# A change to a kernel

A Trainium2 kernel in raw Bass. Each change is traced through the code before it is run; then its result is given, and at the end why.

## The inputs

From the reference program:

~~~python
D_MODEL = 1024
BATCH = 1
SEQ = 1024
DEPTH = 1
DEC_BATCH = 8
DEC_SEQ = 1
PAST_LEN = 1024
PAGE_SIZE = 128
MIX_W = D_MODEL
LRU_W = MIX_W // 2
LRU_BLOCKS = 8
LRU_BW = LRU_W // LRU_BLOCKS
CONV_W = 4
LRU_C = 8.0
N_HEADS = 8
HEAD_DIM = (MIX_W - LRU_W) // N_HEADS
ATT_W = N_HEADS * HEAD_DIM
N_KV_HEADS = 2
KV_GROUP = N_HEADS // N_KV_HEADS
ROT_DIM = HEAD_DIM // 4
ROPE_THETA = 500000.0
IDX_HEADS = 4
IDX_DIM = 64
TOPK_MAX = 256
Q_BLOCK = 128
D_FF = -(-8 * D_MODEL // (3 * 256)) * 256
EPS = 1e-6
IN_SIZES = (LRU_W, LRU_W, ATT_W, N_KV_HEADS * HEAD_DIM, N_KV_HEADS * HEAD_DIM,
            IDX_HEADS * IDX_DIM, IDX_DIM, IDX_HEADS)
IN_W = sum(IN_SIZES)
kernel_name = 'hymba_rglru_dsa_decode_step'
~~~

The reference program's inputs, by name, type and shape:

~~~text
x_prompt: float32 [1, 1024, 1024]
x_sample: float32 [8, 1, 1024]
cache_k: float32 [1, 80, 128, 2, 64]
cache_v: float32 [1, 80, 128, 2, 64]
cache_ik: float32 [1, 80, 128, 64]
state_h: float32 [1, 8, 512]
state_conv: float32 [1, 8, 3, 512]
page_table: int32 [8, 8]
c_prompt: float32 [1, 1024]
c_sample: float32 [8, 1024]
ada_w: float32 [1, 1024, 6144]
ada_b: float32 [1, 6144]
ln1_g: float32 [1, 1024]
w_in: float32 [1, 1024, 2116]
conv_w: float32 [1, 4, 512]
conv_b: float32 [1, 512]
lru_wa: float32 [1, 8, 64, 64]
lru_ba: float32 [1, 512]
lru_wx: float32 [1, 8, 64, 64]
lru_bx: float32 [1, 512]
lru_lambda: float32 [1, 512]
q_norm_g: float32 [1, 64]
k_norm_g: float32 [1, 64]
gn_lru_g: float32 [1, 512]
gn_att_g: float32 [1, 512]
w_out: float32 [1, 1024, 1024]
ln2_g: float32 [1, 1024]
w_gate: float32 [1, 1024, 2816]
w_up: float32 [1, 1024, 2816]
w_down: float32 [1, 2816, 1024]
~~~

## The kernel

This version passes the check below. Parts that the changes do not touch are left out, as marked.

~~~python
from contextlib import ExitStack
import numpy as np
import concourse.bass as bass
from concourse import mybir
P = 128
ALU = mybir.AluOpType
ACT = mybir.ActivationFunctionType
AX = mybir.AxisListType
F32 = mybir.dt.float32
F32R = mybir.dt.float32r
BF16 = mybir.dt.bfloat16
I32 = mybir.dt.int32
D = 1024
KD = D // P
T = 1024
NB = 8
NTOK = T + NB
NCH = 3
CW = NTOK // NCH
TAIL = CW - NB
# ... lines 21 to 23 left out
LT = LRU // P
# ... lines 25 to 31 left out
PG = 8
NPOOL = 80
NKEY = PG * P + 1
# ... lines 35 to 51 left out
NPAIR = NB // 2
# ... lines 53 to 61 left out
SLOTS = 3
U_ALL = U_FFN + FB * UPB
S_OFF = {}
_o = 0
for _i in range(FIRST_SEL, NTT):
    S_OFF[_i] = _o
    _o += P * (_i + 1)
S_DEC = _o
S_ALL = _o + NKEY
SEL = [(i, P, P * (i + 1), S_OFF[i]) for i in range(FIRST_SEL, NTT)] + [(NTT, NB, NKEY, S_DEC)]
NSEL = len(SEL)
SEL_ACT = 4
KEY_BITS = 32
def score_banks(i, g):
# ... lines 76 to 84 stand in the diff
ADA = 12
ADA_1 = 4
ADA_ORDER = (2, 3, 0, 1) + tuple(range(4, ADA))
HT = T // 2
ACT_NORM = (1, 4, 6)
NG = NTT * NKV
AHEAD = 2
NLG = (AHEAD + 1) * GRP
def tile_of(n):
    return n // NKV
def first_item(n):
    return 2 + key_count(n) + min(n + 1, NG - 2)
def q_item(n):
    return n if n < 2 else 2 + key_count(n - 2) + (n - 2)
# ... lines 99 to 106 left out
def unit_bit(u):
    return UNIT_BIT[u]
# ... lines 109 to 112 left out
def build(nc, a, o):
    ctx = ExitStack()
    with ctx:
        def sb(name, shape, dt=F32):
            return ctx.enter_context(nc.sbuf_tensor(name, shape, dt))
        def sem(name):
            return ctx.enter_context(nc.semaphore(name))
# ... lines 120 to 130 left out
        nsp = sb("nsp", [P, 4, LT])
# ... lines 132 to 134 left out
        keyK = sb("keyK", [P, NSEL], I32)
        keyC = sb("keyC", [P, NSEL], I32)
        keyXs = [sb(f"keyX{i}", [P, NSEL], I32) for i in range(2)]
        keyX = keyXs[0]
        keyM = sb("keyM", [P, NSEL], I32)
        keep = sb("keep", [P, NSEL], I32)
        keyN = sb("keyN", [P, NSEL], I32)
        keyL = sb("keyL", [P, 2, NSEL], I32)
        negb = sb("negb", [P, 1])
        cnt = sb("cnt", [P, NSEL])
# ... lines 145 to 156 left out
        RH, RP = base, base + 2 * KD * NTOK * 4
        size = 2 * KD * NTOK * 4 + 146688 + 1024
        ctx.enter_context(nc.sbuf_tensor("arena", [P, size // 4], F32))
        def at(name, shape, off, dt=F32):
            return nc.alloc_sbuf_tensor_at(name, shape, dt, offset=off)
        A_X = RP + 27328
        hH = at("hH", [P, KD, NTOK], RH, F32R)
        hL = at("hL", [P, KD, NTOK], RH + KD * NTOK * 4, F32R)
        xin = at("xin", [P, NTT, D], RH)
# ... lines 166 to 169 left out
        xhat = at("xhat", [P, KD, NTOK], RH)
        adaS = [at("ada_scale", [P, KD, 1024], RP), at("ada_shift", [P, KD, 1024], RH + KD * NTOK * 4)]
# ... lines 172 to 204 left out
        IPG = RP + 130304
        ipg = [at(f"ipg{i}", [P, PG, P], IPG + 4096 * i) for i in range(NPAIR)]
        ikb = [at(f"ikb{i}", [P, PG * P], RP + 8192 if i == 0 else IPG + 4096 * (i - 1)) for i in range(NPAIR)]
        reld = at("reld", [32, PG * P], IPG)
        sqh = [at(f"squares{j}", [P, ALLT, (h1 - h0) * HD], off) for j, ((h0, h1), off) in
               enumerate(zip(PHASE_HEADS, (IPG, IPG + 4608, Q5 + 16576)))]
        rth = [at(f"rotary{j}", [P, 4, ALLT * (h1 - h0) * HALF], off) for j, ((h0, h1), off) in
               enumerate(zip(PHASE_HEADS, (IPG + 13824, IPG, Q5 + 25792)))]
        bits = at("bits", [P, 62], RP + 15872, I32)
        bounds = at("bounds", [P, NSEL], RP + 16128)
        junk = at("junk", [P, S_ALL], RP + 27648, BF16)
        eqb = at("eqb", [P, NKEY], RP + 29760)
        preb = at("preb", [P, NKEY], RP + 33920)
        xr = at("xr", [P, LT, NTOK + 3], Q5)
        gel = at("gel", [P, LT, NTOK], Q5 + 16576)
        adb = at("adb", [P, KD, 512], IPG)
        mrowb = [at(f"mrowb{i}", [P, 256], off) for i, off in enumerate((RP + 38304, RP + 146688))]
        kT = at("kT", [P, NKV, 2, T], RH, F32R)
        stk = at("stk", [P, NH, 2, HD], RH + 16384)
        qT = at("qT", [P, NLG, P], RH + 20480, F32R)
        lg = [at(f"lg{i}", [P, T], off) for i, off in
              enumerate([RH + 26624 + 4096 * i for i in range(9)] + [RP + 27648, RP + 31744, RING + 32768])]
        pT = [at(f"pT{i}", [P, GRP * P], Q5 + 2048 * i) for i in range(4)]
# ... lines 228 to 234 stand in the diff
        vpg = [at(f"vpg{i}", [P, PG, P], off) for i, off in
               enumerate([Q5 + 8192, Q5 + 12288, Q5, Q5 + 4096] + [IPG + 4096 * i for i in range(4)])]
        kbT = [at(f"kbT{i}", [P, NKEY], RP + 39744 + 4160 * i) for i in range(2)]
        dlg = at("dlg", [64, NKEY], RP + 48064)
        dpT = at("dpT", [P, PG * 64 + 32], RP + 52192)
        qb = at("qb", [P, NB, 72], RP + 54368)
        knew = at("knew", [P, NB], RP + 56672)
        ptl = at("ptl", [NB, 96], RP + 56704)
        ddg = at("ddg", [64, 64], RP + 57088)
        pvS = at("pvS", [P, 2 * P], RP + 57344)
        gsq = at("gsq", [P, KD, NTOK], RH)
        nr = [at("nr0", [P, NTOK], RP + 22976), at("nr1", [P, NTOK], RP + 18432)]
        gss = at("gss", [P, LT, NB], Q5 + 14880)
        sqs = at("sqs", [P, KD, NB], Q5 + 15008)
        dgg = [at(f"dgg{g}", [P, ALLT, P], RH + 33024 + 16512 * g) for g in range(2)]
        mixH = at("mixH", [P, KD, NTOK], RH, F32R)
        mixL = at("mixL", [P, KD, NTOK], RH + KD * NTOK * 4, F32R)
        h2H = at("h2H", [P, KD, NTOK], RH, F32R)
        h2L = at("h2L", [P, KD, NTOK], RH + KD * NTOK * 4, F32R)
# ... lines 254 to 261 left out
        yo = [at(f"yo{i}", [P, D], RH + 4096 * i) for i in range(ALLT)]
        ps = ctx.enter_context(nc.psum_tensor("ps", [P, 8, 512], F32))
        spill = nc.dram_tensor("x_feature_major", (P, KD, NTOK), F32).ap()
        def wide(b):
            return ps[:, b:b + 3, 0:CW]
        def cols(ap):
            return ap.rearrange("p (c n) -> p c n", c=NCH)
# ... lines 269 to 273 left out
        s_ada = [sem(f"ada_loaded{i}") for i in range(ADA_1)]
# ... lines 275 to 277 left out
        s_nsp = sem("softplus_ready")
        s_adp = sem("ada_product")
        s_row = sem("ada_row_evacuated")
        s_modk = sem("ada_columns")
# ... lines 282 to 320 left out
        s_ivp = [sem(f"index_then_v_pages_loaded{i}") for i in range(NPAIR)]
# ... lines 322 to 326 left out
        s_diq = sem("decode_index_query")
        s_diw = sem("decode_index_query_laid_out")
        s_dnk = sem("decode_new_key_product")
        s_dnr = sem("decode_new_key_relu")
        s_dsc = sem("decode_scores")
        s_thr = sem("threshold_ready")
        s_sgn = sem("signs_summed")
        s_kept = sem("kept_keys_marked")
        s_sel = sem("selection_done")
        s_wr = [sem(f"unit_loaded{i}") for i in range(SLOTS)]
        s_wH = sem("unit_high")
        s_wL = sem("unit_low")
        s_un = sem("unit_used")
        s_lev = sem("lru_evacuated")
# ... lines 341 to 347 stand in the diff
        s_lt = sem("lasts_transposed")
        s_lte = sem("lasts_evacuated")
        s_kl = sem("k_low")
        s_kt = sem("k_transposed")
# ... lines 352 to 358 stand in the diff
        s_pn = sem("probs_scaled")
        s_bt = sem("bank_transposed")
        s_bte = sem("bank_evacuated")
        s_pv = sem("key_block_mixed")
        s_hd = sem("heads_placed")
        s_dqt = sem("decode_q_transposed")
        s_dqe = sem("decode_q_evacuated")
        s_dkt = sem("decode_keys_transposed")
        s_dke = sem("decode_keys_evacuated")
        s_dlg = sem("decode_logits")
        s_dmx = sem("decode_max")
        s_dex = sem("decode_exp")
        s_dpn = sem("decode_probs")
        s_dpt = sem("decode_probs_transposed")
# ... lines 373 to 415 left out
        def _(sp):
# ... lines 417 to 443 left out
            def index_pages(b):
                for g in range(PG):
                    page = sp.value_load(pt_sb[0:1, b * PG + g:b * PG + g + 1], min_val=0, max_val=NPOOL - 1)
                    sp.dma_start(ipg[b // 2][:, g, (b % 2) * HD:(b % 2 + 1) * HD],
                                 a["cache_ik"][0][bass.ds(page, 1), :, :].rearrange("a s d -> (a s) d")
                                 ).then_inc(s_ivp[b // 2], 16)
# ... lines 450 to 481 left out
            def load_ada(j):
                if j > ADA_1:
# ... lines 484 to 495 left out
            load_ada(ADA_1)
            for u in range(SLOTS, 6):
                load_lru(u)
            load_ada(ADA_1 + 1)
            load_lru(6)
            load_ada(ADA_1 + 2)
            load_lru(7)
            for j in range(ADA_1 + 3, ADA):
                load_ada(j)
            def pages(dst, name, ready, b):
                for g in range(PG):
                    page = sp.value_load(pt_sb[0:1, b * PG + g:b * PG + g + 1], min_val=0, max_val=NPOOL - 1)
                    sp.dma_start(dst[b][:, g, :],
                                 a[name][0][bass.ds(page, 1)].rearrange("a s k d -> (a s) (k d)")
                                 ).then_inc(ready, 16)
            sp.wait_ge(s_qkr, 1)
            sp.dma_start(o["k_prompt"][0, 0].rearrange("(t p) k d -> p t (k d)", p=P),
                         qk[:, 0:NTT, NH * HD:QK]).then_inc(s_kvst, 16)
# ... lines 514 to 520 stand in the diff
                pages(kpg, "cache_k", s_pg, b)
            for b in (4, 5):
                pages(vpg, "cache_v", s_ivp[b // 2], b)
            def load_out(g):
                n = g % KD
                load_unit(U_OUT + g, out_src[:, :, n * P:(n + 1) * P])
            for g in range(SLOTS):
                sp.wait_ge(s_dkt, g + 1)
                load_out(g)
            sp.wait_ge(s_hd, NG)
            sp.dma_start(xT[:, 0:3, :], spill[:, 0:3, :]).then_inc(s_spill, 16)
            for b in range(2, 4):
                pages(vpg, "cache_v", s_ivp[b // 2], b)
            for g in range(SLOTS, 6):
# ... lines 535 to 577 left out
        def _(pool):
# ... lines 579 to 584 left out
            z_, acc_, z2 = sp2[:, 1, :], sp2[:, 2, :], nsp[:, 2, :]
# ... lines 586 to 597 left out
            pool.tensor_tensor(acc_, acc_, nsp[:, 3, :], ALU.add)
            pool.drain()
            pool.tensor_scalar(nsp[:, 0, :], acc_, -C_LRU, None, ALU.mult)
            pool.tensor_scalar(nsp[:, 1, :], acc_, C_LRU, None, ALU.mult)
            pool.drain().then_inc(s_nsp, 1)
# ... lines 603 to 659 left out
            def conv(c):
                acc, tmp, new = gel[:, 2, :], gel[:, 3, :], xr[:, c, 3:3 + NTOK]
# ... lines 662 to 664 left out
                pool.tensor_copy(lasts[:, 36 + c:48:4], xr[:, c, T:T + 3])
                pool.tensor_copy(lasts[:, 48 + c:80:4], xr[:, c, 3 + T:3 + NTOK])
                pool.tensor_scalar(acc[:, 0:T], xr[:, c, 0:T], cw[0], vec[:, V_CB + c:V_CB + c + 1], ALU.mult, ALU.add)
                pool.tensor_scalar(acc[:, T:NTOK], cst[:, :, 0, c], cw[0], vec[:, V_CB + c:V_CB + c + 1],
                                   ALU.mult, ALU.add)
                for i in range(1, 3):
                    pool.tensor_scalar(tmp[:, 0:T], xr[:, c, i:i + T], cw[i], None, ALU.mult)
# ... lines 672 to 691 left out
            pool.memset(xr[:, :, 0:3], 0.0)
# ... lines 693 to 716 left out
        def _(act):
            A = nc.scalar.activation
            act.wait_ge(s_c, 16 * 3)
            A(c_si[:], c_in[:], ACT.Silu).then_inc(s_csi, 1)
            act.wait_ge(s_clr, 1)
            A(sqj[0:NB, :], xs_in[:], ACT.Square, accum_out=ssq[0:NB, NTT:ALLT])
            act.drain()
            for i in range(NTT):
                act.wait_ge(s_x[i], 16)
                A(sqj[:], xin[:, i, :], ACT.Square, accum_out=ssq[:, i:i + 1])
# ... lines 727 to 729 left out
            A(ssq[:], ssq[:], ACT.Sqrt).then_inc(s_rt, 1)
            act.wait_ge(s_mte, 3)
            A(sp2[:, 0, :], sp2[:, 0, :], ACT.Exp, scale=-1.0).then_inc(s_exl, 1)
            def ada_row(j, rows):
                act.wait_ge(s_adp, j + 1)
                if j >= 2:
                    act.wait_ge(s_modk, j - 1)
# ... lines 737 to 748 left out
            def normed_high(m):
                hf, k = m // KD, m % KD
                tok = slice(hf * HT, (hf + 1) * HT)
                if k in ACT_NORM:
                    if m >= 4:
                        act.wait_ge(s_l, m - 2)
                    A(tt[m % 4][:], xhat[:, k, tok], ACT.Identity, bias=mod[:, k, 0:1], scale=g1p[:, k, 0:1])
# ... lines 756 to 775 left out
            def scores_relu(i, h0=0, h1=IH):
                w = P * (i + 1)
                for h in range(h0, h1):
# ... lines 779 to 783 left out
                    A(relu[g % 2][:, 0:w], ps[:, b0:b1, :].rearrange("p b n -> p (b n)")[:, 0:w],
# ... lines 785 to 808 left out
            A(nkey[:], ps[0:32, 6, 0:1], ACT.Relu).then_inc(s_dnr, 1)
# ... lines 810 to 823 left out
            A(reld[:], ps[0:32, 6:8, :].rearrange("p b n -> p (b n)"), ACT.Relu).then_inc(s_dir, 1)
# ... lines 825 to 841 left out
            def signs(r):
                act.wait_ge(s_thr, r + 1)
                for n in range(SEL_ACT, NSEL):
                    i, m, w, off = SEL[n]
                    ins = A(junk[0:m, off:off + w], score[0:m, off:off + w], ACT.Sign, scale=-1.0,
                            bias=keyXs[r % 2][0:m, n:n + 1].bitcast(F32), accum_out=cnt[0:m, n:n + 1])
                act.drain().then_inc(s_sgn, 1)
            def unit_evac(u):
                act.wait_ge(s_un, u + 1)
                if u >= 1:
                    act.wait_ge(s_modk, ADA_1 + u)
                bank = 3 * ((u + 1) % 2)
                if u < LT:
                    nc.scalar.copy(cols(xr[:, u, 3:3 + NTOK]), wide(bank))
                else:
                    if u == LT + 2:
                        act.wait_ge(s_xc, LT)
                    A(cols(gel[:, u - LT, :]), wide(bank), ACT.Gelu_apprx_tanh)
                for q in range(4 if u >= 1 else 0):
                    g = 4 * ADA_ORDER[ADA_1 + u - 1] + q
                    A(mod[:, g, :], ps[:, bank + 2, CW + q * 9:CW + q * 9 + 9], ACT.Identity,
# ... lines 863 to 865 left out
            for r in range(KEY_BITS):
# ... lines 867 to 870 left out
                for j, (h0, h1) in enumerate(PHASE_HEADS):
                    if r == PHASE_BIT[j] + 1:
                        act.wait_ge(s_qv, j + 1)
                        A(rstd[:, :, h0:h1], rstd[:, :, h0:h1], ACT.Sqrt).then_inc(s_qr, 1)
                for u in range(NU_LRU):
                    if unit_bit(u) == r:
                        unit_evac(u)
                    if u >= SLOTS and high_bit(u) == r:
                        high(u)
            for u in range(NU_LRU):
                if unit_bit(u) >= KEY_BITS:
                    unit_evac(u)
                    if u + SLOTS < NU_LRU:
                        high(u + SLOTS)
            def gates(c):
                act.wait_ge(s_gp, 2 * c + 1)
                A(cols(ga[c][:]), wide(0), ACT.Sigmoid, bias=vec[:, V_BA + c:V_BA + c + 1]).then_inc(s_gs, 1)
# ... lines 888 to 894 stand in the diff
                               ps[:, 6 + i % 2, :].rearrange("p (k t) -> p k t", k=NKV)).then_inc(s_kte, 1)
            def converted(n):
                i, m, w, off = SEL[n]
# ... lines 898 to 918 stand in the diff
                else:
                    act.wait_ge(s_bt, q_item(2 * i - 1) + 1)
                nc.scalar.copy(stk[:, :, 0, :].bitcast(F32R),
                               qk[:, i, 0:NH * HD].rearrange("p (h d) -> p h d", h=NH)).then_inc(s_qs, 1)
            def q_evac(n):
                act.wait_ge(s_bt, q_item(n) + 1)
                if n > AHEAD:
                    act.wait_ge(s_lg, GRP * (n - AHEAD))
                s = n % (AHEAD + 1)
                nc.scalar.copy(qT[:, GRP * s:GRP * (s + 1), :],
                               ps[:, 4 + q_item(n) % 2, :].rearrange("p (h t) -> p h t", h=GRP)).then_inc(s_bte, 1)
            def exponential(g):
                act.wait_ge(s_lm, g + 1)
                buf = lg[g % NLG][:, 0:P * (tile_of(g // GRP) + 1)]
                A(buf, buf, ACT.Exp, bias=nb[:, g % NLG:g % NLG + 1], scale=-1.0,
                  accum_out=psum_r[:, g % NLG:g % NLG + 1]).then_inc(s_ex, 1)
            def probs_out(n, step):
                item, kb = first_item(n) + step, key_count(n) + step
                act.wait_ge(s_bt, item + 1)
# ... lines 938 to 947 stand in the diff
                exponential(g)
            for n in range(NG):
                i, new = tile_of(n), n + AHEAD
                if new < NG:
                    q_evac(new)
                    if new % NKV == 1 and tile_of(new) + 1 < NTT:
                        q_high(tile_of(new) + 1)
                for step in range(max(GRP + 1, i + 1)):
                    if step <= i:
                        probs_out(n, step)
                    if new < NG and 1 <= step <= GRP:
                        exponential(GRP * new + step - 1)
                if n in CONVERT_AT:
                    converted(2 + CONVERT_AT.index(n))
            def group_square(n):
                if n < LT:
                    A(gsq[:, n, :], gel[:, n, :], ACT.Square).then_inc(s_gsq, 1)
                else:
                    A(gsq[:, n, 0:T].rearrange("p (t n) -> p t n", t=NTT), attT[:, 0:NTT, n - LT, :],
                      ACT.Square).then_inc(s_gsq, 1)
# ... lines 968 to 976 left out
            def group_root(n):
                act.wait_ge(s_gv, n + 1)
                r = (rstd[:, :, 0:2], nr[1][:, T:NTOK])[n]
                A(r, r, ACT.Sqrt).then_inc(s_gr, 1)
# ... lines 981 to 993 left out
            def squared(g):
# ... lines 995 to 1000 left out
                elif g >= 2 * KD + 2:
                    act.wait_ge(s_st2, g - 2 * KD + 1)
                dst = sum2[c][:, 0:w] if n == 0 and c < 2 else nsq[g % 2][:, 0:w]
                A(dst, xT[:, n, t0:t0 + w], ACT.Square).then_inc(s_sq2, 1)
            def root2(c):
                t0, w = OUT_CHUNKS[c]
                act.wait_ge(s_v2, c + 1)
                A(nr2[:, t0:t0 + w], nr2[:, t0:t0 + w], ACT.Sqrt).then_inc(s_r2, 1)
            def normed2_high(c, d):
                t0, w = OUT_CHUNKS[c][0], OUT_PROMPT[c]
                act.wait_ge(s_t2, KD * c + d + 1)
                A(h2H[:, d, t0:t0 + w], n2[d % 2][:, 0:w], ACT.Identity,
# ... lines 1013 to 1040 left out
            A(dlg[:], dlg[:], ACT.Exp, bias=dsm[:, 1:2], scale=SCALE, accum_out=dsm[:, 2:3]).then_inc(s_dex, 1)
# ... lines 1042 to 1060 left out
            A(gss[:], attT[:, NTT, :, 0:NB], ACT.Square).then_inc(s_gsq, 1)
# ... lines 1062 to 1081 left out
            for d in range(KD):
                t0, w = OUT_CHUNKS[2][0], OUT_PROMPT[2]
                act.wait_ge(s_t2, 2 * KD + d + 2)
                A(h2H[:, d, t0:t0 + w], n2[d % 2][:, 0:w], ACT.Identity,
# ... lines 1086 to 1096 left out
            def gate_act(f, par, b, i=None):
# ... lines 1098 to 1101 left out
                A(cols(sg[:]), wide(0), ACT.Silu).then_inc(s_sg, 1)
# ... lines 1103 to 1142 left out
        def _(dve):
            V = nc.vector
            def stt(out, in0, scalar, in1, op0, op1):
                return V.scalar_tensor_tensor(out=out, in0=in0, scalar=scalar, in1=in1, op0=op0, op1=op1)
# ... lines 1147 to 1167 left out
            stt(sp2[:, 0, :], lam, -1.0, lam, ALU.mult, ALU.max).then_inc(s_mte, 1)
            V.tensor_scalar(nsp[:, 3, :], lam, -1.0, 0.0, ALU.mult, ALU.max)
# ... lines 1170 to 1188 left out
            def modulation(g0, bank, ready):
                dve.wait_ge(s_modk, ready)
# ... lines 1191 to 1205 left out
            modulation(0, 7, ADA_1)
# ... lines 1207 to 1229 left out
            V.memset(cnt[:], 0.0)
# ... lines 1231 to 1256 left out
            def scores_added(i, sc):
                w = P * (i + 1)
                for h in range(IH):
# ... lines 1260 to 1262 left out
                    if h == 0:
                        V.tensor_scalar(sc, relu[g % 2][:, 0:w], iw, None, ALU.mult).then_inc(s_sa, 1)
                    else:
                        stt(sc, relu[g % 2][:, 0:w], iw, sc, ALU.mult, ALU.add).then_inc(s_sa, 1)
# ... lines 1267 to 1275 left out
            for n in range(SEL_ACT, NSEL):
# ... lines 1277 to 1305 left out
            for i in range(4, NTT):
                sc = score[:, S_OFF[i]:S_OFF[i] + P * (i + 1)]
                scores_added(i, sc)
                V.tensor_tensor(sc[:, P * i:P * (i + 1)], sc[:, P * i:P * (i + 1)], caus, ALU.add)
# ... lines 1310 to 1315 left out
            def count(op, thr, n0=0, n1=NSEL):
                for n in range(n0, n1):
                    i, m, w, off = SEL[n]
                    V.tensor_scalar(junk[0:m, off:off + w], score[0:m, off:off + w], thr[0:m, n:n + 1].bitcast(F32), 0.0,
                                    op, ALU.add, accum_out=cnt[0:m, n:n + 1])
            def candidates(r):
# ... lines 1322 to 1326 left out
                else:
                    for n, dst in enumerate((dropped[:], raised)):
                        bit = flips[:, 2 * r - 2 + n:2 * r - 1 + n].to_broadcast([P, NSEL])
# ... lines 1330 to 1336 left out
            limit, flips = ps[:, 7, 440:440 + NSEL], ps[:, 7, 448:510].bitcast(I32)
            raised = ps[:, 7, 432:432 + NSEL].bitcast(I32)
# ... lines 1339 to 1342 left out
            def ada_row_late(j):
                dve.wait_ge(s_adp, j + 1)
                dve.wait_ge(s_modk, j)
                for h in range(2):
                    V.tensor_copy(mrowb[h][:], ps[:, 6, 256 * h:256 * h + 256])
                dve.drain().then_inc(s_row, 1)
            for r in range(KEY_BITS):
                candidates(r)
                count(ALU.is_ge, keyXs[r % 2], 0, SEL_ACT)
                dve.drain()
                V.tensor_tensor(keep[:, 0:SEL_ACT], cnt[:, 0:SEL_ACT], limit[:, 0:SEL_ACT], ALU.is_ge)
                for j, (h0, h1) in enumerate(PHASE_HEADS):
                    root = rstd[:, :, h0:h1]
                    if r == PHASE_BIT[j]:
                        dve.wait_ge(s_qsq, j + 1)
                        V.tensor_reduce(root, sqh[j][:].rearrange("p t (h d) -> p t h d", d=HD), AX.X, ALU.add)
                        dve.drain()
                        V.tensor_scalar(root, root, 1.0 / HD, EPS, ALU.mult, ALU.add)
                        dve.drain().then_inc(s_qv, 1)
                    elif r == PHASE_BIT[j] + 2:
                        dve.wait_ge(s_qr, j + 1)
                        V.reciprocal(root, root)
                        dve.drain().then_inc(s_qi, 1)
                for u in range(LT + 1):
                    if unit_bit(u) + 1 == r:
                        ada_row_late(ADA_1 + u)
                dve.wait_ge(s_sgn, r + 1)
                V.tensor_tensor(keep[:, SEL_ACT:], limit[:, SEL_ACT:], cnt[:, SEL_ACT:], ALU.is_ge)
                dve.drain()
                V.copy_predicated(keyXs[(r + 1) % 2][:], keep[:], raised).then_inc(s_thr, 1)
                dve.drain()
            V.tensor_scalar(keyM[:], keyX[:], 31, -2147483648, ALU.arith_shift_right, ALU.bitwise_or)
# ... lines 1375 to 1381 stand in the diff
            V.tensor_scalar(keyL[:, 0, :], keyL[:, 0, :], 1, None, ALU.add)
            dve.drain()
            V.tensor_scalar(keyN[:], keyL[:, 0, :], 16, None, ALU.arith_shift_right)
            dve.drain()
            V.tensor_tensor(keyL[:, 1, :], keyL[:, 1, :], keyN[:], ALU.add)
            V.tensor_scalar(keyL[:, 0, :], keyL[:, 0, :], 65535, None, ALU.bitwise_and)
            dve.drain()
            V.tensor_scalar(keyL[:, 1, :], keyL[:, 1, :], 16, None, ALU.logical_shift_left)
            dve.drain()
            V.tensor_tensor(keyC[:], keyL[:, 1, :], keyL[:, 0, :], ALU.bitwise_or)
            dve.drain()
# ... lines 1393 to 1398 stand in the diff
            dve.drain()
            V.copy_predicated(keyK[:, SEL_ACT:], keep[:, SEL_ACT:], keyC[:, SEL_ACT:])
            dve.drain()
            top_mask(keyK)
            V.tensor_tensor(keyX[:], keyK[:], keyM[:], ALU.bitwise_xor)
            dve.drain()
            V.tensor_scalar(keyN[:], keyX[:], 0x7FFFFFFF, None, ALU.bitwise_and)
            V.memset(keyC[:], 0)
            dve.drain()
            V.tensor_scalar(keep[:], keyN[:], float(1 << 23), None, ALU.is_lt)
            dve.drain()
            V.copy_predicated(keyX[:], keep[:], keyC[:])
            dve.drain()
            count(ALU.is_gt, keyX)
            dve.drain()
# ... lines 1414 to 1432 stand in the diff
                V.tensor_tensor(kT[:, :, 1, keys], ps[:, 6 + i % 2, :].rearrange("p (k t) -> p k t", k=NKV),
                                kT[:, :, 0, keys].bitcast(F32), ALU.subtract).then_inc(s_kl, 1)
# ... lines 1435 to 1473 stand in the diff
                V.tensor_tensor_scan(h[:, 0:T], a[:, 0:T], h[:, 0:T], 0.0, ALU.mult, ALU.add)
                dve.drain()
                V.tensor_tensor(h[:, T:NTOK], h[:, T:NTOK], a[:, T:NTOK], ALU.add)
                V.tensor_copy(lasts[:, c:c + 1], h[:, T - 1:T])
                dve.drain()
                V.tensor_copy(lasts[:, 4 + c:36:4], h[:, T:NTOK])
                V.tensor_tensor(gel[:, c, :], gel[:, c, :], h[:], ALU.mult)
                dve.drain().then_inc(s_lh, 1)
                if c == LT - 1:
                    V.tensor_copy(vnew[:], vt[0:NB, NTT, :])
            def q_low(i):
                dve.wait_ge(s_qs, i + 1)
                V.tensor_tensor(stk[:, :, 1, :].bitcast(F32R),
# ... lines 1487 to 1498 left out
                bias = score[:, S_OFF[i]:S_OFF[i] + w] if i >= FIRST_SEL else cmask[:, 2 * P - w:]
                src = ps[:, 2 * (g % 2):2 * (g % 2) + 2, :].rearrange("p b n -> p (b n)")[:, 0:w]
                V.tensor_tensor_reduce(lg[g % NLG][:, 0:w], src, bias, -SCALE, 3.0e38, ALU.add, ALU.min,
                                       accum_out=nb[:, g % NLG:g % NLG + 1]).then_inc(s_lm, 1)
            def inverse(n):
                s = GRP * (n % (AHEAD + 1))
                dve.wait_ge(s_ex, GRP * (n + 1))
                V.reciprocal(pinv[:, s:s + GRP], psum_r[:, s:s + GRP])
            def scaled_probs(g):
                buf = lg[g % NLG][:, 0:P * (tile_of(g // GRP) + 1)]
                V.tensor_scalar(buf, buf, pinv[:, g % NLG:g % NLG + 1], None, ALU.mult).then_inc(s_pn, 1)
            def place(n):
                i, kv = n // NKV, n % NKV
# ... lines 1512 to 1518 stand in the diff
            dve.wait_ge(s_kvst, 96)
            inverse(0)
            dve.drain()
            for h in range(GRP):
                scaled_probs(h)
            for n in range(NG):
                new = n + AHEAD
                if n + 1 < NG:
                    inverse(n + 1)
                    dve.drain()
                for step in range(GRP):
                    if new < NG:
                        masked(GRP * new + step)
                    if n + 1 < NG:
                        scaled_probs(GRP * (n + 1) + step)
                    if step == 1 and n >= 1:
# ... lines 1535 to 1542 stand in the diff
            V.memset(qb[:], 0.0)
            dve.drain()
            dq = ps[:, 7, 0:32].rearrange("p (c b) -> p c b", c=4)
            for c in range(4):
                for par in range(2):
                    h, kv = 2 * c + par, c // 2
                    V.tensor_copy(qb[kv * 64:(kv + 1) * 64, :, h], dq[par * 64:(par + 1) * 64, c, :])
            dve.drain().then_inc(s_dqe, 1)
            V.tensor_copy(knew[:], ps[:, 7, 32:40]).then_inc(s_dqe, 1)
            V.memset(dpT[:, PG * 64:], 0.0)
            V.memset(ptl[:, 64:96], 0.0)
            dve.wait_ge(s_lt, 1)
            V.tensor_copy(lrow[:], ps[0:80, 3, 0:P]).then_inc(s_lte, 1)
            V.memset(samp2[:], 0.0)
# ... lines 1557 to 1574 left out
            def mix_scaled(c, n):
# ... lines 1576 to 1580 left out
                stt(src, src, vec[:, col:col + 1], r, ALU.mult, ALU.mult).then_inc(s_gt, 1)
# ... lines 1582 to 1594 left out
            def residual(g):
# ... lines 1596 to 1601 left out
                stt(xp, ps[:, bank, 0:w], mod[:, 16 + n, 0:1], xp, ALU.mult, ALU.add)
# ... lines 1603 to 1622 left out
            def normed2(c, d):
                t0, w = OUT_CHUNKS[c][0], OUT_PROMPT[c]
                stt(n2[d % 2][:, 0:w], xT[:, d, t0:t0 + w], g1p[:, d, 0:1], nr2[:, t0:t0 + w],
                    ALU.mult, ALU.mult).then_inc(s_t2, 1)
            def normed2_low(c, d):
                t0, w = OUT_CHUNKS[c][0], OUT_PROMPT[c]
                dve.wait_ge(s_h2, KD * c + (c == 2) + d + 1)
                stt(h2L[:, d, t0:t0 + w], n2[d % 2][:, 0:w], mod[:, 24 + d, 0:1],
# ... lines 1631 to 1699 left out
            for c in range(LT):
                stt(attT[:, NTT, c, 0:NB], attT[:, NTT, c, 0:NB], vec[:, V_GA + c:V_GA + c + 1],
# ... lines 1702 to 1753 left out
            def product(f, b, i=None):
# ... lines 1755 to 1759 left out
                V.tensor_tensor(cols(af[:]), wide(3), cols(sg[:]), ALU.mult).then_inc(s_af, 1)
# ... lines 1761 to 1765 left out
            def down_add(q, b, i=None, by_chunk=False):
                n, c = (q % KD, q // KD) if by_chunk else (q // NCH, q % NCH)
                n24 = i * 48 if i is not None else 0
                w = CW if c < 2 else TAIL
                bank = 6 + q % 2 if by_chunk else down_bank(q)
                dve.wait_ge(s_dn, n24 + (24 * b + q + 2))
                xp = xT[:, n, c * CW:c * CW + w]
                if c == 2:
                    V.tensor_tensor(samp2[:, n, :], samp2[:, n, :], ps[:, bank, TAIL:CW], ALU.add)
                stt(xp, ps[:, bank, 0:w], mod[:, 40 + n, 0:1], xp, ALU.mult, ALU.add).then_inc(s_dne, 1)
# ... lines 1776 to 1799 left out
        def _(pe):
# ... lines 1801 to 1833 left out
            def ada_columns(j, rows, bank):
# ... lines 1835 to 1839 left out
                ins.then_inc(s_modk, 1)
# ... lines 1841 to 1902 left out
            def page_keys(p):
                b0 = 2 if p < 2 else 4
                pe.wait_ge(s_ivp[p], 16 * 2 * PG)
# ... lines 1906 to 1987 left out
            def ada_late(j):
                pe.wait_ge(s_ada[0], 16 * (j - ADA_1 + 2))
# ... lines 1990 to 1994 left out
            def ada_columns_late(j, bank, c0):
# ... lines 1996 to 1999 left out
                ins.then_inc(s_modk, 1)
            def unit(u, hi, lo, b0):
                s = u % SLOTS
                for k in range(KD):
                    for c in range(NCH):
                        cc = slice(c * CW, (c + 1) * CW)
                        dst = ps[:, b0 + c, 0:CW]
# ... lines 2007 to 2010 left out
            for u in range(NU_LRU):
# ... lines 2012 to 2018 left out
                else:
                    ada_columns_late(ADA_1 + u - 1, 3 * ((u + 1) % 2) + 2, CW)
                ada_late(ADA_1 + u)
# ... lines 2022 to 2033 left out
            for c in range(LT):
                pe.wait_ge(s_xc, c + 1)
                for gate in range(2):
                    if c == 0:
                        pe.wait_ge(s_lev, NU_LRU)
                    else:
                        pe.wait_ge(s_gs, 2 * c - 1 + gate)
                    for n in range(NCH):
                        ins = mm(ps[:, 3 * gate + n, 0:CW], wbd[:, gate, c, :],
                                 xr[:, c, 3 + n * CW:3 + (n + 1) * CW], start=True, stop=True)
                    ins.then_inc(s_gp, 1)
                if c == 0:
                    ada_columns_late(ADA - 1, 6, 0)
                elif c == 2:
                    pe.wait_ge(s_lmod, 1)
                    keys_turned(0)
# ... lines 2050 to 2056 stand in the diff
                if item >= 2:
                    pe.wait_ge(s_bte, item - 1)
                for h in range(GRP):
                    ins = tr(ps[:, 4 + item % 2, h * P:(h + 1) * P],
                             stk[:, GRP * (n % 2) + h].rearrange("p r d -> p (r d)"), ident)
                ins.then_inc(s_bt, 1)
            def logits(g):
                n = g // GRP
                if g % GRP == 0:
                    pe.wait_ge(s_bte, q_item(n) + 1)
                if g >= 2:
                    pe.wait_ge(s_lm, g - 1)
                for n0, w in halves(P * (tile_of(n) + 1)):
                    dst = ps[:, 2 * (g % 2) + n0 // 512, 0:w]
# ... lines 2071 to 2076 left out
                if k == 0:
                    pe.wait_ge(s_pn, GRP * (n + 1))
                pe.wait_ge(s_bte, item - 1)
                for h in range(GRP):
                    ins = tr(ps[:, 4 + item % 2, h * P:(h + 1) * P],
                             lg[(GRP * n + h) % NLG][:, k * P:(k + 1) * P], ident)
                ins.then_inc(s_bt, 1)
            def mixed(n, k):
                if k == 0 and n >= 2:
                    pe.wait_ge(s_hd, n - 1)
                pe.wait_ge(s_bte, first_item(n) + k + 1)
                heads = pT[(key_count(n) + k) % 4][:].rearrange("p (c r t) -> p r c t", c=2, r=2)
                value = vt[:, k, (n % NKV) * HD:(n % NKV + 1) * HD]
                for par in range(2):
# ... lines 2091 to 2097 stand in the diff
                logits(g)
            behind = None
            for n in range(NG):
                i, new = tile_of(n), n + AHEAD
                if new < NG:
                    q_transposed(new)
                for step in range(max(GRP, i + 1)):
                    if step <= i:
                        transposed(n, step)
                        if behind is not None:
                            mixed(*behind)
                        behind = (n, step)
                    if new < NG and step < GRP:
                        logits(GRP * new + step)
            mixed(*behind)
            pe.wait_ge(s_hd, NG)
            pe.wait_ge(s_sel, NSEL)
            for c, (n0, n) in enumerate(halves(NKEY)):
# ... lines 2116 to 2122 left out
            def decode_logits(b):
                pe.wait_ge(s_dke, 2 * (b + 1))
                for c, (n0, n) in enumerate(halves(NKEY)):
# ... lines 2126 to 2166 left out
            def out_group(g):
# ... lines 2168 to 2181 left out
                for k in range(KD):
                    if n == 0:
                        if c < 2 or k < LT:
                            pe.wait_ge(s_gL, KD * c + k + 1)
                        elif k == LT:
# ... lines 2187 to 2211 left out
            for r in (0, 1):
# ... lines 2213 to 2216 left out
                for h in range(2):
                    pe.wait_ge(s_ivp[2 * r + h], 2 * 16 * PG * 2)
                for g in range(PG):
                    for q in range(4):
                        b = 4 * r + q
                        ins = mm(ps[32 * q:32 * q + 32, 4, r * P:(r + 1) * P],
                                 dpT[:, g * 64 + 8 * b:g * 64 + 8 * b + 32], vpg[b][:, g, :],
# ... lines 2224 to 2242 left out
            def first_units():
                for q, (k0, c) in enumerate(((0, 0), (0, 1), (1, 0), (1, 1), (0, 2), (1, 2))):
                    u = U_FFN + k0
                    s = u % SLOTS
                    cc = slice(c * CW, (c + 1) * CW)
                    dst = ps[:, 3 * k0 + c, 0:CW]
# ... lines 2249 to 2254 left out
                    for k in range(KD):
                        if k == 0:
                            pe.wait_ge(s_l2, (KD, 2 * KD, 2 * KD + 2)[c])
                        elif c == 2 and k0 == 0:
# ... lines 2259 to 2273 left out
            def down(u, par, b, i=None):
# ... lines 2275 to 2280 left out
                for n in range(KD):
                    for c in range(NCH):
                        q = n * NCH + c
                        pe.wait_ge(s_dne, n24 + (24 * b + max(q - 4, 0) + 1))
                        dst = ps[:, down_bank(q), 0:CW]
                        cc = slice(c * CW, (c + 1) * CW)
# ... lines 2287 to 2299 left out
            def y_transposed(i):
# ... lines 2301 to 2305 left out
                for hf in range(2):
                    if 3 <= i < 3 + Y_SPLIT:
                        pe.wait_ge(s_yea, 2 * (i - 3) + hf + 1)
                    elif i >= 3 + Y_SPLIT:
# ... lines 2310 to 2318 left out
            for q in range(24):
                n, c = q % KD, q // KD
                pe.wait_ge(s_dne, 24 * (FB - 1) + max(q - 1, 0) + 1)
                for f in range(2):
                    hi, lo = (wH[u % SLOTS], wL[u % SLOTS]) if f == 0 else (wlast[1], wlast[2])
                    dst, cc = ps[:, 6 + q % 2, 0:CW], slice(c * CW, (c + 1) * CW)
# ... lines 2325 to 2328 left out
                if q in Y_AFTER:
                    y_transposed(Y_AFTER.index(q))
            for i in range(len(Y_AFTER), ALLT):
                y_transposed(i)
_INS = ['x_prompt', 'x_sample', 'cache_k', 'cache_v', 'cache_ik', 'state_h', 'state_conv', 'page_table',
# ... lines 2334 to 2379 left out
~~~

## The check

Each version is built for the chip and then run in the instruction-level simulator with its race detector on. The run must end, and the outputs must be finite and agree with the reference within bounds. A version can fail by a data race, a semaphore race, a deadlock, NaN or inf, wrong values, a read of memory that it has not written, or a refusal by the build. The simulator fills memory that was never written with NaN and refuses most reads of bytes that still belong to an earlier tile. The race detector takes semaphore waits and drains, with what follows from them, as order. Queue order serves between TensorE's matmuls and transposes, except in the row-tile case below; on another engine it does not order a compute instruction's write after an earlier compute instruction's read, whatever the distance. It also counts as data races, when nothing orders them, two engines on one PSUM bank and 32-partition quadrant, reads included; two matmuls from different row tiles of one tiling mode into one bank and quadrant; and two Pool instructions in which different Q7 cores both read or both write the same 16 partitions, the cores being counted from each operand's start partition. A wait on an engine's compute instruction covers its earlier compute instructions. Most reads of SBUF or PSUM bytes last written under another tensor's name are refused, padding included.

## Change 1, to the kernel above

~~~diff
--- before.py
+++ after.py
@@ -76,9 +76,10 @@
     return (2 + g % 2, 3 + g % 2) if i < 4 else (2 * (g % 2), 2 * (g % 2) + 2)
 PHASE_BIT = (8, 14, 20)
 PHASE_HEADS = ((NH, NH + NKV), (0, NH // 2), (NH // 2, NH))
-UNIT_BIT = (20, 22, 25, 27, 30, 32, 32, 32)
+UNIT_BIT = (20, 22, 25, 28, 31, 32, 32, 32)
 SCAN_AT = (1, 3, 5, 7)
-CONVERT_AT = (3, 5, 7, 9, 11)
+CONVERT_AT = (3, 5, 7, 9, 13)
+TIE_AT = ((2, 4, 6, 8), (9, 10, 11, 12))
 Y_SPLIT = 5
 Y_AFTER = (10, 13, 17, 19, 21)
 DN_BANKS = (6, 7, 0, 1, 2)
@@ -228,7 +229,10 @@
         cmask = at("cmask", [P, 2 * P], RP + 35840)
         ga = [at(f"decay{c}", [P, NTOK], RING + 4128 * c) for c in range(LT)]
         gg = [at(f"input{c}", [P, NTOK], RING + 4128 * (LT + c) if c < LT - 1 else IPG) for c in range(LT)]
-        gt = [at(f"root{c}", [P, NTOK], RH + 20480 + 4128 * c) for c in range(LT)]
+        gt = [at(f"root{c}", [P, NCH, T], RH + 26624 + 4096 * NCH * c)[:, :, T // 2:T // 2 + CW] for c in range(LT - 1)]
+        gt.append(at(f"root{LT - 1}", [P, NCH, CW], IPG + 4128)[:])
+        late_eq = at("late_eq", [P, NKEY], IPG + 8256)
+        late_pre = at("late_pre", [P, NKEY], IPG + 12384)
         lrow = at("lrow", [80, P], RP + 58400)
         attT = at("attT", [P, ALLT, LT, P], RP)
         kpg = [at(f"kpg{i}", [P, PG, P], RING + 4096 * slot) for i, slot in enumerate((2, 0, 1, 7, 3, 4, 5, 6))]
@@ -341,7 +345,8 @@
         s_xc = sem("conv_done")
         s_gp = sem("gate_product")
         s_gs = sem("gate_sigmoid")
-        s_ga = sem("decay_ready")
+        s_gx = sem("lru_input_gated")
+        s_a2 = sem("decay_squared")
         s_lu = sem("lru_root_input")
         s_lq = sem("lru_root")
         s_lh = sem("lru_tile_done")
@@ -352,7 +357,6 @@
         s_kte = sem("k_evacuated")
         s_qs = sem("q_stack_high")
         s_ql = sem("q_stack_low")
-        s_cm = sem("causal_mask_laid_out")
         s_lg = sem("logits_ready")
         s_lm = sem("logits_masked")
         s_ex = sem("exponentials_ready")
@@ -514,7 +518,11 @@
             sp.dma_start(o["k_sample"][0].rearrange("b t k d -> (b t) (k d)"),
                          qk[0:NB, NTT, NH * HD:QK]).then_inc(s_kvst, 16)
             sp.wait_ge(s_lu, LT)
-            for b in (0, 1, 6, 7):
+            for b in range(2):
+                pages(vpg, "cache_v", s_ivp[b // 2], b)
+            sp.wait_ge(s_kept, NSEL)
+            sp.wait_ge(s_lh, LT - 1)
+            for b in (6, 7):
                 pages(vpg, "cache_v", s_ivp[b // 2], b)
             sp.wait_ge(s_lh, LT)
             for b in range(NB):
@@ -888,7 +896,7 @@
                 act.wait_ge(s_gp, 2 * c + 2)
                 A(cols(gg[c][:]), wide(3), ACT.Sigmoid, bias=vec[:, V_BX + c:V_BX + c + 1]).then_inc(s_gs, 1)
                 act.drain()
-                A(gt[c][:], ga[c][:], ACT.Tanh, scale=nsp[:, 1, c:c + 1])
+                A(gt[c], cols(ga[c][:]), ACT.Tanh, scale=nsp[:, 1, c:c + 1])
             def keys_high(i):
                 act.wait_ge(s_kt, i + 1)
                 nc.scalar.copy(kT[:, :, 0, 2 * i * P:2 * (i + 1) * P],
@@ -898,21 +906,6 @@
                 act.wait_ge(s_kept, n + 1)
                 sc = score[0:m, off:off + w]
                 A(sc, sc, ACT.Identity, scale=-NEG, bias=negb[0:m, :]).then_inc(s_sel, 1)
-            act.wait_ge(s_nsp, 1)
-            gates(0)
-            gates(1)
-            gates(2)
-            keys_high(0)
-            gates(3)
-            keys_high(1)
-            keys_high(2)
-            act.drain()
-            for c in range(LT):
-                A(ga[c][:], ga[c][:], ACT.Exp, scale=nsp[:, 0, c:c + 1]).then_inc(s_ga, 1)
-            keys_high(3)
-            for c in range(LT):
-                act.wait_ge(s_lu, c + 1)
-                A(gt[c][:], gt[c][:], ACT.Sqrt).then_inc(s_lq, 1)
             def q_high(i):
                 if i == 0:
                     act.wait_ge(s_qkr, 1)
@@ -938,10 +931,33 @@
                 if kb >= 4:
                     act.wait_ge(s_pv, kb - 3)
                 nc.scalar.copy(pT[kb % 4][:], ps[:, 4 + item % 2, :]).then_inc(s_bte, 1)
+            def decay_squared(c):
+                act.wait_ge(s_gx, c + 1)
+                A(xr[:, c, 3:3 + NTOK], ga[c][:], ACT.Square).then_inc(s_a2, 1)
+            act.wait_ge(s_nsp, 1)
+            gates(0)
+            gates(1)
             q_high(0)
+            gates(2)
+            keys_high(0)
+            gates(3)
+            keys_high(1)
+            keys_high(2)
+            act.drain()
+            for c in range(LT):
+                A(ga[c][:], ga[c][:], ACT.Exp, scale=nsp[:, 0, c:c + 1])
+            keys_high(3)
+            act.drain()
+            decay_squared(0)
+            decay_squared(1)
             q_evac(0)
+            decay_squared(2)
+            decay_squared(3)
             q_evac(1)
             q_high(1)
+            for c in range(LT):
+                act.wait_ge(s_lu, c + 1)
+                A(gt[c], gt[c], ACT.Sqrt).then_inc(s_lq, 1)
             converted(0)
             converted(1)
             for g in range(AHEAD * GRP):
@@ -1375,7 +1391,6 @@
             dve.drain()
             V.tensor_tensor(keyK[:], keyX[:], keyM[:], ALU.bitwise_xor)
             dve.drain()
-            ada_row_late(ADA_1 + 5)
             V.tensor_scalar(keyL[:, 0, :], keyK[:], 65535, None, ALU.bitwise_and)
             V.tensor_scalar(keyL[:, 1, :], keyK[:], 16, None, ALU.arith_shift_right)
             dve.drain()
@@ -1393,6 +1408,7 @@
             top_mask(keyC)
             V.tensor_tensor(keyX[:], keyC[:], keyM[:], ALU.bitwise_xor)
             dve.drain()
+            ada_row_late(ADA_1 + 5)
             count(ALU.is_ge, keyX, SEL_ACT)
             dve.drain()
             V.tensor_scalar(keep[:, SEL_ACT:], cnt[:, SEL_ACT:], float(TOPK), None, ALU.is_ge)
@@ -1414,19 +1430,27 @@
             V.tensor_scalar(cnt[:], cnt[:], -1.0, float(TOPK), ALU.mult, ALU.add)
             dve.drain()
             ada_row_late(ADA_1 + 6)
-            def ties(n):
+            def tie_step(n, step):
                 i, m, w, off = SEL[n]
                 thr = keyX[0:m, n:n + 1].bitcast(F32)
                 sc = score[0:m, off:off + w]
-                e, p = eqb[0:m, 0:w], preb[0:m, 0:w]
-                V.tensor_scalar(e, sc, thr, None, ALU.is_equal)
-                dve.drain()
-                V.tensor_tensor_scan(p, e, e, 0.0, ALU.add, ALU.max)
-                dve.drain()
-                stt(e, p, cnt[0:m, n:n + 1], e, ALU.is_le, ALU.mult)
-                dve.drain()
-                stt(sc, sc, thr, e, ALU.is_gt, ALU.add)
-                dve.drain().then_inc(s_kept, 1)
+                e, p = (eqb, preb) if n < 2 else (late_eq, late_pre)
+                e, p = e[0:m, 0:w], p[0:m, 0:w]
+                if step == 0:
+                    V.tensor_scalar(e, sc, thr, None, ALU.is_equal)
+                    dve.drain()
+                elif step == 1:
+                    V.tensor_tensor_scan(p, e, e, 0.0, ALU.add, ALU.max)
+                    dve.drain()
+                elif step == 2:
+                    stt(e, p, cnt[0:m, n:n + 1], e, ALU.is_le, ALU.mult)
+                    dve.drain()
+                else:
+                    stt(sc, sc, thr, e, ALU.is_gt, ALU.add)
+                    dve.drain().then_inc(s_kept, 1)
+            def ties(n):
+                for step in range(4):
+                    tie_step(n, step)
             def keys_low(i):
                 dve.wait_ge(s_kte, i + 1)
                 keys = slice(2 * i * P, 2 * (i + 1) * P)
@@ -1435,39 +1459,22 @@
             ties(0)
             ties(1)
             ada_row_late(ADA_1 + 7)
+            dve.wait_ge(s_modk, ADA)
             ties(2)
-            ties(3)
-            dve.wait_ge(s_modk, ADA)
             g0 = 4 * ADA_ORDER[ADA - 1]
             V.tensor_tensor(mod[:, g0:g0 + 4, :], ps[:, 6, 0:4 * (1 + NB)].rearrange("p (g b) -> p g b", b=1 + NB),
                             vec[:, V_ADA + g0:V_ADA + g0 + 4].unsqueeze(2).to_broadcast([P, 4, 1 + NB]), ALU.add)
             dve.wait_ge(s_lev, NU_LRU)
             dve.drain().then_inc(s_lmod, 1)
-            ties(4)
-            keys_low(0)
-            ties(5)
-            keys_low(1)
-            ties(6)
             V.memset(cmask[:, 0:P], 0.0)
             V.tensor_copy(cmask[:, P:2 * P], caus)
-            dve.drain().then_inc(s_cm, 1)
+            dve.drain()
             def gated(c):
                 dve.wait_ge(s_gs, 2 * c + 2)
-                V.tensor_tensor(gg[c][:], gg[c][:], xr[:, c, 3:3 + NTOK], ALU.mult)
-            keys_low(2)
-            for c in range(LT):
-                gated(c)
-            dve.drain()
-            for c in range(LT):
-                dve.wait_ge(s_ga, c + 1)
-                V.tensor_tensor(xr[:, c, 3:3 + NTOK], ga[c][:], ga[c][:], ALU.mult)
+                V.tensor_tensor(gg[c][:], gg[c][:], xr[:, c, 3:3 + NTOK], ALU.mult).then_inc(s_gx, 1)
+            def rooted(c):
+                V.tensor_tensor(cols(gg[c][:]), cols(gg[c][:]), gt[c], ALU.mult)
                 dve.drain()
-                stt(gt[c][:], xr[:, c, 3:3 + NTOK], 1.0, gt[c][:], ALU.add, ALU.mult).then_inc(s_lu, 1)
-            keys_low(3)
-            for c in range(LT):
-                dve.wait_ge(s_lq, c + 1)
-                V.tensor_tensor(gg[c][:], gg[c][:], gt[c][:], ALU.mult)
-            dve.drain()
             def scan(c):
                 a, h = ga[c], gg[c]
                 V.tensor_tensor(a[:, T:NTOK], a[:, T:NTOK], stT[:, c:32:4], ALU.mult)
@@ -1512,7 +1519,20 @@
                 dve.wait_ge(s_pv, key_count(n + 1))
                 V.tensor_copy(attT[:, i, 2 * kv:2 * kv + 2, :],
                               ps[:, 6 + n % 2, 0:2 * P].rearrange("p (c t) -> p c t", c=2)).then_inc(s_hd, 1)
+            gated(0)
+            ties(3)
+            gated(1)
+            keys_low(0)
+            ties(4)
+            gated(2)
+            keys_low(1)
             q_low(0)
+            gated(3)
+            keys_low(2)
+            keys_low(3)
+            for c in range(LT):
+                dve.wait_ge(s_a2, c + 1)
+                stt(gt[c], cols(xr[:, c, 3:3 + NTOK]), 1.0, gt[c], ALU.add, ALU.mult).then_inc(s_lu, 1)
             for g in range(AHEAD * GRP):
                 masked(g)
             q_low(1)
@@ -1535,8 +1555,14 @@
                         place(n - 1)
                 if new < NG and new % NKV == 1 and tile_of(new) + 1 < NTT:
                     q_low(tile_of(new) + 1)
+                if n < LT:
+                    dve.wait_ge(s_lq, n + 1)
+                    rooted(n)
                 if n in SCAN_AT:
                     scan(SCAN_AT.index(n))
+                for t in range(2):
+                    if n in TIE_AT[t]:
+                        tie_step(5 + t, TIE_AT[t].index(n))
             place(NG - 1)
             dve.drain()
             dve.wait_ge(s_dqt, 1)
@@ -2050,7 +2076,6 @@
             for i in range(1, NTT // 2):
                 keys_turned(i)
             pe.wait_ge(s_kl, NTT // 2)
-            pe.wait_ge(s_gs, 2 * LT)
             def q_transposed(n):
                 item = q_item(n)
                 pe.wait_ge(s_ql, tile_of(n) + 1)
@@ -2091,7 +2116,7 @@
                     ins = mm(ps[par * HD:(par + 1) * HD, 6 + n % 2, 0:2 * P], value, heads[:, par],
                              start=(k == 0), stop=(k == tile_of(n)))
                 ins.then_inc(s_pv, 1)
-            pe.wait_ge(s_cm, 1)
+            pe.wait_ge(s_gs, 2 * LT)
             q_transposed(0)
             q_transposed(1)
             for g in range(AHEAD * GRP):
~~~

### Trace

1. The diff, in order.
- `UNIT_BIT` entries 3 and 4 go from 27, 30 to 28, 31. `CONVERT_AT` ends in 13, and `TIE_AT` is new.
- `gt[0..2]` move to RH+26624 onward as strided views. `gt[3]` goes to IPG+4128, `late_eq` to IPG+8256 and `late_pre` to IPG+12384.
- Semaphores: `s_ga` and `s_cm` are removed; `s_gx` and `s_a2` are added.
- SP loads V pages 6 and 7 only after `s_kept` NSEL and `s_lh` LT-1.
- ACT: Tanh goes through the new view, `decay_squared` is added, `q_high(0)` and the Sqrt block move.
- DVE: `ada_row_late(ADA_1 + 5)` moves down past `top_mask(keyC)` and the `keyX` xor. Ties are cut into steps, with `SEL` entries 5 and 6 inside the attention loop. The `s_modk` ADA wait comes before `ties(2)`. The gating, root input and `rooted` are rearranged.
- PE: the `s_gs` 2*LT wait replaces the `s_cm` wait.

2. `UNIT_BIT` and its users. LRU_W is 512, so LT = 4, ADA = 12, ADA_1 = 4 and KEY_BITS = 32. There are eight units, u = 0..7, and late ada rows j = ADA_1 + u = 4..11. `unit_bit(u)` returns `UNIT_BIT[u]` directly.
- ACT: `if unit_bit(u) == r: unit_evac(u)` gives r = 20, 22, 25, 28, 31 for units 0..4. Units 5..7 fall under `unit_bit(u) >= KEY_BITS`. All eight are evacuated.
- DVE: `for u in range(LT + 1): if unit_bit(u) + 1 == r: ada_row_late(ADA_1 + u)`, with r in 0..31.

3. The DVE loop by hand, before the change: u=0 at r=21, u=1 at 23, u=2 at 26, u=3 at 28, u=4 at 31. Rows 4..8 were copied in the loop, and explicit calls made rows 9, 10 and 11. After the change: u=0 at r=21, u=1 at 23, u=2 at 26, u=3 at 29, u=4 at r=32. `range(KEY_BITS)` ends at 31, so the fifth never fires. Is row 8 copied anywhere else?

4. The code after the loop starts with `keyM`, then the arithmetic to `keyK`. The old `ada_row_late(ADA_1 + 5)` there is deleted and reinserted after the `keyX` xor. The printed calls after the loop are `ADA_1 + 5`, `+ 6` and `+ 7`, and the stretch from the loop's end to the `+ 5` call is printed whole. No call with `+ 4` exists, so DVE skips row 8 and goes from row 7 to row 9.

5. What waits on row 8? `ada_row_late(9)` begins with `dve.wait_ge(s_adp, 10)` and `dve.wait_ge(s_modk, 9)`. `s_modk` rises once per columns call. The printed tail of the PE unit loop gives `ada_columns_late(ADA_1 + u - 1, ...)` followed by `ada_late(ADA_1 + u)`. Value 9 is the call for j = 8, made in unit 5. Its operand is row 8 in `mrowb`, which only `ada_row_late(8)` fills and announces through `s_row`. The PE wait line itself is left out. Its reads of `mrowb` must be ordered after DVE's `drain().then_inc(s_row, 1)`, and `s_row` is the one printed semaphore for that evacuation.

6. Semaphore values. With one increment per row, `s_row` reaches 8 after rows 0..7. The columns of row 8 need a ninth. The ninth would come from `ada_row_late(9)`, which waits for `s_modk` 9 and thus for those very columns. PE stops in unit 5 before `ada_columns_late(8)` completes. DVE stops at its `s_adp` 10 / `s_modk` 9 waits. ACT stops in `unit_evac(5)`, whose `act.wait_ge(s_modk, ADA_1 + u)` asks for 9. The cycle closes on every schedule.

7. Could moving the `+ 5` call have caused this alone? No: in either position it follows the whole loop, and row 8 is absent before both. The move only delays the stuck wait past more key arithmetic.

8. `gt[0..2]`. Each chunk uses columns 512..855 of lg0..lg8. `masked` writes past column 511 only from tile 4, which is new = 8 at n = 6. `rooted` ends at n = 3 and drains. Earlier readers of `hL` there are PE unit matmuls, which precede the `s_gp` that ACT waits for. This closes. qT, at RH+20480..26624, is now free of the roots.

9. `late_eq`, `late_pre` and `gt[3]` lie over `adb` (IPG..IPG+16384), which PE reads until the last ada product. The `s_modk` ADA wait is before `ties(2)`, and ACT's `gates(3)` follows `s_gp` 8. With w = 1025, `late_pre` reaches RP+146788, 100 bytes into `mrowb[1]` at RP+146688. That case runs at n = 9..12, after `s_modk` ADA, so it is ordered. The arena ends at RP+147712.

10. V pages 6 and 7 cover IPG+8192..16384, so they touch the late tie buffers and the last 64 bytes of `gt[3]`. `s_kept` NSEL comes at n = 12, and `s_lh` 3 comes at n = 5, after `rooted(3)`. Both increments sit on drains. Pages 0 and 1 cover the upper part of `xr`, whose last readers are covered by `s_lu` LT. These close.

11. `decay_squared(c)` overwrites `xr` after `s_gx` c+1, and the PE gate reads of it are behind `s_gp`. `s_lu` waits `s_a2` c+1, and Sqrt waits `s_lu`. `cmask` at RP+35840 overlaps `preb` only for `ties(1)`, which is drained; later ties use `late_pre`. No second fault appears.

12. Weighing: the rearranged buffers and handshakes hold on the printed lines. The missing `ada_row_late(8)` is certain, and it is met before any of the new attention-loop code. The forecast is a hang among DVE, PE and ACT around `s_modk` 9. The only unseen link is the PE's wait for `s_row`.

Verdict before the run: it deadlocks (chance of passing: 4 in 100).

### Result

The version deadlocked.

~~~text
DeadlockException: Deadlock detected!
simulate(): machine quiescent with 38 timeline(s) still parked — deadlock:
  core 0 I-1217: parked on SemWait { wait: SyncWait { sync_type: semaphore, id: 120, ant_name: Some("ada_product"), wait_mode: sem_ge_imm, wait_value: Some(10), wait_reg: None }, receive_overhead_ns: 0 }
  core 0 I-3484: parked on SemWait { wait: SyncWait { sync_type: semaphore, id: 185, ant_name: Some("unit_high"), wait_mode: sem_ge_imm, wait_value: Some(9), wait_reg: None }, receive_overhead_ns: 35 }
  core 0 I-4120: parked on SemWait { wait: SyncWait { sync_type: semaphore, id: 122, ant_name: Some("ada_columns"), wait_mode: sem_ge_imm, wait_value: Some(9), wait_reg: None }, receive_overhead_ns: 8 }
[cut]
~~~

## Trying a fix

Steps 3 to 6 found this fault: bit 31 for unit 4 puts row 8 at r = 32, outside `range(KEY_BITS)`. The `ada_product` wait for 10 is SP's, in `load_ada(10)`; the `ada_columns` wait for 9 is ACT's `unit_evac(5)`. A repair must copy row 8 between rows 7 and 9.

~~~diff
--- before.py
+++ after.py
@@ -1388,4 +1388,5 @@
                 V.copy_predicated(keyXs[(r + 1) % 2][:], keep[:], raised).then_inc(s_thr, 1)
                 dve.drain()
+            ada_row_late(ADA_1 + 4)
             V.tensor_scalar(keyM[:], keyX[:], 31, -2147483648, ALU.arith_shift_right, ALU.bitwise_or)
             dve.drain()
~~~

The call after the loop waits for `s_adp` 9 and `s_modk` 8, both supplied by PE in unit 4 once row 7 is copied at r = 29. Its drain gives the ninth `s_row`, so the columns of row 8 and `unit_evac(5)` can proceed, with unit 4 still evacuated at r = 31. The new order meets no cycle on the printed lines. What remains is a fault in the rearranged attention loop that the hang hid, in a buffer reuse or a left-out wait. Chance of passing: 80 in 100.

The patched version passed the check.

The pass confirms that the call for row 8 after the loop ends the hang and that no second fault lay behind it in the simulator; the patched version was not run on a chip. The patch cures the fault, adds no other order and gives up no part of the change. Bit 30 for unit 4 would be another place to mend, untested, at the cost of that entry's shift.

## Why change 1 failed

The rule comes from the code's loop bound: a row copied one trip after its unit's bit is copied inside the loop only when that bit is at most 30. Before the change the entry 30 met that bound exactly. A chip would hang too, because the semaphore waits cannot be satisfied (not run), and the Trainium skill's page on debugging hangs names this as a kernel-level cause.

The trace in hindsight. Steps 3 and 4 decided it, and they hold. Step 6 offered two DVE waits; the message shows a wait for the first one's value, but on SP, and the printed part holds neither DVE wait. Steps 5 and 6 rested on the left-out PE wait for the evacuated row; the deadlock supports it without printing it. The new buffer overlays and handshakes of steps 8 to 11 also stand in the patched version, so its pass settles them for the simulator only.

To carry over. When a schedule constant is shifted and a consumer fires at that constant plus one, run the consumer's last trip against its loop bound and confirm that every row is still handled once.
